# A change to a kernel

A Trainium2 kernel in Tile for eight cores. Each change is traced through the code before it is run; then its result is given, and at the end why.

## The inputs

From the reference program:

~~~python
D_MODEL = 1024
BATCH = 1
SEQ = 512
DEPTH = 1
ATTN_HEADS = 8
ATTN_HEAD_DIM = 64
ATTN_WIDTH = ATTN_HEADS * ATTN_HEAD_DIM
GMLP_GROUPS = 8
GMLP_GROUP_DIM = 64
GMLP_WIDTH = GMLP_GROUPS * GMLP_GROUP_DIM
MIX_WIDTH = ATTN_WIDTH + GMLP_WIDTH
IN_COLS = 3 * ATTN_WIDTH + 2 * GMLP_WIDTH
Q_BLOCK = 128
GMLP_CHUNK = 128
PEER_HEADS = 8
PEER_N_KEYS = 128
PEER_N_EXPERTS = PEER_N_KEYS * PEER_N_KEYS
PEER_QUERY_DIM = 256
PEER_HALF = PEER_QUERY_DIM // 2
PEER_TOPK = 16
PEER_TOKEN_BLOCK = 128
PLE_DIM = 256
LN_EPS = 1e-5
DEEPNORM_ALPHA = (2.0 * DEPTH) ** 0.25
DEEPNORM_BETA = (8.0 * DEPTH) ** -0.25
kernel_name = "hybrid_sb_attn_gmlp_peer_deepnorm"
_drawn_inputs = setup_float32
def setup_float32(seed: int = 0) -> dict:
    key = jax.random.key(0)
    ks = jax.random.split(key, 24)
    f32 = jnp.float32
    n = lambda k, shape, s: jax.random.normal(k, shape, f32) * s
    L = DEPTH
    return {
        "x": n(ks[0], (BATCH, SEQ, D_MODEL), 1.0),
        "p": n(ks[1], (DEPTH, BATCH, SEQ, PLE_DIM), 1.0),
        "w_in": n(ks[2], (L, D_MODEL, IN_COLS), D_MODEL ** -0.5),
        "attn_out_g": 1.0 + n(ks[3], (L, ATTN_WIDTH), 0.05),
        "gmlp_vn_g": 1.0 + n(ks[4], (L, GMLP_WIDTH), 0.05),
        "gmlp_vn_b": n(ks[5], (L, GMLP_WIDTH), 0.02),
        "gmlp_ws": n(ks[6], (L, GMLP_GROUPS, GMLP_CHUNK, GMLP_CHUNK), GMLP_CHUNK ** -0.5),
        "gmlp_bs": 1.0 + n(ks[7], (L, GMLP_GROUPS, GMLP_CHUNK), 0.1),
        "gmlp_out_g": 1.0 + n(ks[8], (L, GMLP_WIDTH), 0.05),
        "w_out": n(ks[9], (L, MIX_WIDTH, D_MODEL), MIX_WIDTH ** -0.5 * DEEPNORM_BETA),
        "ln1_g": 1.0 + n(ks[10], (L, D_MODEL), 0.05),
        "ln1_b": n(ks[11], (L, D_MODEL), 0.02),
        "peer_wq": n(ks[12], (L, D_MODEL, PEER_HEADS * PEER_QUERY_DIM), D_MODEL ** -0.5),
        "peer_subkeys": n(ks[13], (L, PEER_HEADS, 2, PEER_N_KEYS, PEER_HALF), PEER_HALF ** -0.5),
        "peer_u": n(ks[14], (L, PEER_N_EXPERTS, D_MODEL), D_MODEL ** -0.5),
        "peer_v": n(ks[15], (L, PEER_N_EXPERTS, D_MODEL), DEEPNORM_BETA),
        "ln2_g": 1.0 + n(ks[16], (L, D_MODEL), 0.05),
        "ln2_b": n(ks[17], (L, D_MODEL), 0.02),
        "ple_wproj": n(ks[18], (L, PLE_DIM, D_MODEL), PLE_DIM ** -0.5 * DEEPNORM_BETA),
        "ple_wgate": n(ks[19], (L, D_MODEL, D_MODEL), D_MODEL ** -0.5),
        "ple_bgate": n(ks[20], (L, D_MODEL), 0.02),
        "ln3_g": 1.0 + n(ks[21], (L, D_MODEL), 0.05),
        "ln3_b": n(ks[22], (L, D_MODEL), 0.02),
    }
def setup_float32(seed=0):
    import zlib
    import numpy as np
    out = dict(_drawn_inputs(seed))
    spreads = {}
    factors = {'gmlp_vn_b': 3.793, 'ln2_b': 2.969, 'ple_bgate': 29.207, 'ln3_b': 2.835}
    for name, (base, spread) in spreads.items():
        noise = np.random.default_rng([zlib.crc32(name.encode()), seed]).standard_normal(out[name].shape)
        drawn = base * np.exp(spread * noise) if base else spread * noise
        out[name] = __import__('jax').numpy.asarray(drawn.astype(out[name].dtype))
    for name, factor in factors.items():
        out[name] = (out[name] * factor).astype(out[name].dtype)
    return out
def setup_inputs():
    return {k: jnp.asarray(v).astype(jnp.bfloat16) for k, v in setup_float32(0).items()}
~~~

## The kernel

This version passes the check below. Parts that the changes do not touch are left out, as marked.

~~~python
from concourse import mybir
import concourse.bass as bass
BF = mybir.dt.bfloat16
F32 = mybir.dt.float32
F16 = mybir.dt.float16
I32 = mybir.dt.int32
ALU = mybir.AluOpType
ACT = mybir.ActivationFunctionType
RG = [list(range(8))]
CORES = ("core_a", "core_b", "hbm")
ALPHA = 2.0 ** 0.25
EPS = 1e-5
def input_shard_spec():
    return {
        "p": (None, None, CORES, None),
        "gmlp_vn_g": (None, CORES),
        "gmlp_vn_b": (None, CORES),
        "gmlp_ws": (None, CORES, None, None),
        "gmlp_bs": (None, CORES, None),
        "peer_wq": (None, None, CORES),
        "peer_subkeys": (None, CORES, None, None, None),
        "peer_u": (None, CORES, None),
        "peer_v": (None, CORES, None),
    }
def kernel(tc, ins, outs):
    nc = tc.nc
    out = outs[0]
    pid = nc.sync.partition_id()
    with tc.tile_pool(name="sb", bufs=1) as sb, tc.psum_pool(name="ps", bufs=1) as ps:
        with tc.manual_schedule():
            _body(tc, nc, ins, out, pid, sb, ps)
def _body(tc, nc, ins, out, pid, sb, ps):
    def T(shape, dt, name, **kw):
        return sb.tile(shape, dt, name=name, **kw)
    def P(shape, dt, name, tag, bufs):
        return ps.tile(shape, dt, name=name, tag=tag, bufs=bufs)
    def Z(shape, name, dt=F32):
        return P(shape, dt, name, "z", 4)
    def M(shape, name, dt=F32):
        return P(shape, dt, name, "m", 2)
    def TP(shape, name, dt=BF):
        return P(shape, dt, name, "tp", 2)
    dma = nc.sync.dma_start
    def power(o, i, e, n=1):
        nc.gpsimd.tensor_tensor(out=o, in0=i, in1=expo[e][:, 0:n], op=ALU.pow)
    def variance(nm, v, pst, eps=0.0):
        nc.vector.tensor_scalar(out=nm, in0=pst[:], scalar1=-1.0, scalar2=None, op0=ALU.mult)
        nc.vector.scalar_tensor_tensor(out=v, in0=pst[:, 0:1], scalar=nm[:, 0:1], in1=nm[:, 1:2], op0=ALU.mult, op1=ALU.subtract)
        if eps:
            nc.vector.tensor_scalar(out=v, in0=v, scalar1=eps, scalar2=None, op0=ALU.add)
    def moments(pst, pair, st, eps=True):
        if eps:
            nc.tensor.matmul(pst[:], onesf[:], epsr[:], start=True, stop=False)
        for i, t in enumerate(st):
            nc.tensor.matmul(pst[:], pair, t, start=not eps and i == 0, stop=i == len(st) - 1)
# ... lines 56 to 65 left out
    def load_x(tt):
        dma(out=xf[:, tt, :], in_=xs[tt * 128:tt * 128 + 128, :])
    def load_win(slot, seg):
        dma(out=win[:, :, slot, :], in_=w3[:, :, bass.ds(pid * 64 + seg * 512, 64)])
# ... lines 70 to 78 left out
    def load_wor(k, gs=(0, 1)):
        for g in gs:
            dma(out=wor[g * 64:g * 64 + 64, k:k + 2, :], in_=wo2[g, :, k:k + 2, :])
    def load_wor1(k, g):
        dma(out=wor[g * 64:g * 64 + 64, k, :], in_=wo2[g, :, k, :])
# ... lines 84 to 93 left out
    def load_u(lo, hi):
        for a in range(lo, hi):
            dma(out=un[a // 8][:, a % 8, :], in_=u3[:, a, :])
# ... lines 97 to 103 left out
    skn = T([128, 2, 128], BF, "skn", tag="skn")
    wqn = T([128, 8, 256], BF, "wqn", tag="oa1")
    def load_small():
        for dh in range(2):
            dma(out=x_nat[dh * 64:dh * 64 + 64, :], in_=xs[bass.ds(pid * 64, 64), dh * 512:dh * 512 + 512])
        dma(out=skn[:], in_=ins["peer_subkeys"][0, 0].rearrange("p n k -> n p k"))
    def load_wqn(k):
        wq3 = ins["peer_wq"][0].rearrange("(k p) c -> p k c", p=128)
        dma(out=wqn[:, k:k + 4, :], in_=wq3[:, k:k + 4, :])
    gdma = nc.gpsimd.dma_start
    rows = {}
    def load_rows(names):
        for nm, tag in names:
            r = T([128, 512], BF, "r_" + nm, tag=tag)
            for dh in range(2):
                dma(out=r[dh * 64:dh * 64 + 64, :], in_=ins[nm][0, dh * 512:dh * 512 + 512].partition_broadcast(64))
            rows[nm] = r
    def load_rows4(names):
        for nm, tag in names:
            r = T([128, 256], BF, "r_" + nm, tag=tag)
            for c in range(4):
                dma(out=r[c * 32:c * 32 + 32, :], in_=ins[nm][0, c * 256:c * 256 + 256].partition_broadcast(32))
            rows[nm] = r
# ... lines 127 to 142 left out
    expo = {-0.5: T([128, 4], F32, "expm")}
# ... lines 144 to 146 left out
    onesf = T([1, 128], F32, "onesf")
    nc.gpsimd.memset(onesf[:], 1.0)
    epsr = T([1, 2], F32, "epsr")
# ... lines 150 to 161 left out
    for i, nm in enumerate(("ln1_g", "ln1_b", "ln2_g", "ln2_b")):
# ... lines 163 to 168 left out
        sl = slice(h * 64, h * 64 + 64)
# ... lines 170 to 177 left out
    with tc.collective(replica_groups=RG, shared_outs=[t[:] for t in [stall, mixg, mixa] + x1A + [keyr]], sems=7) as cc:
        sems = list(cc.sems)
        def send(dst, src, **kw):
            s = sems.pop(0)
            inc = cc.remote_dma_broadcast_einops(dst, src, remote_sem=s, **kw)
            return lambda: cc.wait_inc(s, inc, acquire=[dst])
        pw = M([128, 512], "pw")
        def warm_up(n):
            for _ in range(n):
                nc.tensor.matmul(pw[:], warm[:, 0:128], warm[:], start=True, stop=True)
        def dummy(n):
            pd = TP([128, 512], "pd", F32)
            for _ in range(n):
                nc.tensor.matmul(pd[:], idb[:], wor[:, 0, 0:512], start=True, stop=True)
        warm_up(5)
        xT = T([128, 8, 512], BF, "xT", tag="gr01")
# ... lines 194 to 204 left out
        def natural(tt):
            for k in range(8):
                nc.tensor.matmul(psV[tt // 2][:, tt % 2, :], xT[:, k, tt * 128:tt * 128 + 128], win[:, k, 3:5, :], start=k == 0, stop=k == 7)
# ... lines 208 to 219 left out
        def gelu_v(i):
            nc.scalar.activation(er[:, 2 * i:2 * i + 2], psV[i][:, :, 64:128], ACT.Erf, scale=0.5 ** 0.5)
            for c in (2 * i, 2 * i + 1):
                nc.vector.scalar_tensor_tensor(out=gv[:, c], in0=er[:, c], scalar=1.0, in1=psV[i][:, c % 2, 64:128], op0=ALU.add, op1=ALU.mult, accum_out=gst[:, c, 0:1])
        def gelu_sq(i):
            for c in (2 * i, 2 * i + 1):
                nc.scalar.activation(gsq[:, c], gv[:, c], ACT.Square, scale=512.0 ** -0.5, accum_out=gst[:, c, 1:2])
        def score(i):
            w = 128 * i + 128
            z = Z([128, w], f"z{i}")
            nc.tensor.matmul(z[:], qT[0:64, i * 128:w], kT[0:64, 0:w], start=True, stop=False, skip_group_check=True)
            nc.tensor.matmul(z[:, i * 128:w], idb[:], zneg[:], start=False, stop=True, skip_group_check=True)
            nc.scalar.activation(om[:, i, 0:w], z[:], ACT.Sigmoid, scale=-1.0)
        def score3():
            for j in (1, 0):
                z = Z([128, 256], f"z3{j}")
                sl = slice(j * 256, j * 256 + 256)
                nc.tensor.matmul(z[:], qT[0:64, 384:512], kT[0:64, sl], start=True, stop=j == 0, skip_group_check=True)
                if j == 1:
                    nc.tensor.matmul(z[:, 128:256], idb[:], zneg[:], start=False, stop=True, skip_group_check=True)
                nc.scalar.activation(om[:, 3, sl], z[:], ACT.Sigmoid, scale=-1.0)
        def scan3():
            for j in (1, 0):
                sl = slice(j * 256, j * 256 + 256)
                nc.vector.tensor_tensor_scan(out=Rb[:, 3, sl][:, ::-1], data0=om[:, 3, sl][:, ::-1], data1=warm[:, 0:256], initial=1.0 if j else Rb[:, 3, 256:257], op0=ALU.mult, op1=ALU.max)
        at_ = T([128, 4, 512], F16, "at_", tag="gr2")
        def scan(i):
            w = 128 * i + 128
            nc.vector.tensor_tensor_scan(out=Rb[:, i, 0:w][:, ::-1], data0=om[:, i, 0:w][:, ::-1], data1=warm[:, 0:w], initial=1.0, op0=ALU.mult, op1=ALU.max)
        def diff(i, eng):
            w = 128 * i + 128
            eng.tensor_tensor(out=at_[:, i, 0:w], in0=Rb[:, i, 1:w + 1], in1=Rb[:, i, 0:w], op=ALU.subtract)
        pws = TP([128, 128], "pws")
        nc.tensor.transpose(pws[:], wsn[:], idb[:])
        pgo = TP([128, 8], "pgo")
        nc.tensor.transpose(pgo[:], gbo[:], idb[0:8, 0:8])
        wT = T([128, 128], BF, "wT")
# ... lines 257 to 262 left out
        scan(0)
        diff(0, nc.gpsimd)
        scan(1)
        diff(1, nc.gpsimd)
        gelu_v(0)
        score(2)
        natural(2)
        natural(3)
        scan(2)
        diff(2, nc.gpsimd)
        gelu_sq(0)
        nc.scalar.copy(vh[:, 0:2], psV[0][:, :, 0:64])
        gelu_v(1)
        score3()
        gelu_sq(1)
        def warm_up2(n):
            pd = Z([128, 512], "pd3")
            for _ in range(n):
                nc.tensor.matmul(pd[:], idb[:], wor[:, 0, 0:512], start=True, stop=True)
        aT = T([128, 4, 512], F16, "aT", tag="gr3")
        def av(i):
            pa = TP([128, 4, 128], f"pa{i}", F16)
            for j in range(i + 1):
                nc.tensor.transpose(pa[:, j], at_[:, i, j * 128:j * 128 + 128], idh[:])
            nc.scalar.copy(aT[:, 0:i + 1, i * 128:i * 128 + 128], pa[:, 0:i + 1])
        def half(ap, u):
            return ap.rearrange("p (r u t) -> p u r t", u=2, t=32)[:, u]
        def av2(i):
            for j in range(i + 1):
                for u in range(2):
                    nc.tensor.matmul(psO[u * 64:u * 64 + 64, i * 64:i * 64 + 64], vh[:, j, :], half(aT[:, j, i * 128:i * 128 + 128], u), start=j == 0, stop=j == i, skip_group_check=True)
        mixO = T([128, 256], F16, "mixO", tag="mixO")
        av(0)
        av(1)
        nc.scalar.copy(vh[:, 2:4], psV[1][:, :, 0:64])
        nc.scalar.preload_act_table(ACT.Gelu)
        rstall = send(stall[:], gst[:].rearrange("p a b -> p (a b)"), repeat="R p f -> S p R f")
# ... lines 300 to 309 left out
        for k in range(8):
            for u in range(2):
                nc.tensor.matmul(psB[u * 64:u * 64 + 64, :], win[:, k, 2, :], half(xT[:, k, :], u), start=k == 0, stop=k == 7)
        psO = M([128, 256], "psO")
        av(2)
        psG = Z([128, 256], "psG")
        def spatial_bias():
            for u in range(2):
                nc.tensor.matmul(psG[u * 64:u * 64 + 64, :], ones1[:], half(bsr[:], u).unsqueeze(1).to_broadcast([1, 4, 2, 32]), start=True, stop=False, skip_group_check=True)
            for u in range(2):
                nc.tensor.matmul(psG[u * 64:u * 64 + 64, :], vnb[:], half(wT[:], u).unsqueeze(1).to_broadcast([128, 4, 2, 32]), start=False, stop=False, skip_group_check=True)
        spatial_bias()
        psk = Z([128, 2, 128], "psk", BF)
        for pp in range(2):
            nc.tensor.transpose(psk[:, pp, :], skn[:, pp, :], idb[:])
        skT = T([128, 2, 128], BF, "skT", tag="skT")
        wqT = T([128, 2, 8, 128], BF, "wqT", tag="oa0")
        pqs = [Z([128, 8, 128], f"pq{pp}", BF) for pp in range(2)]
        def key_proj(ks):
            for pp in range(2):
                for k in ks:
                    nc.tensor.transpose(pqs[pp][:, k, :], wqn[:, k, pp * 128:pp * 128 + 128], idb[:])
# ... lines 332 to 335 left out
        gtot = T([128, 4, 2], F32, "gtot")
        nc.vector.tensor_reduce(out=gtot[:].rearrange("p a b -> p (a b)"), in_=stall[:].rearrange("p r f -> p f r"), axis=mybir.AxisListType.X, op=ALU.add)
        gvar = T([128, 4], F32, "gvar")
        nc.vector.scalar_tensor_tensor(out=gvar[:], in0=gtot[:, :, 0], scalar=1.0 / 512 ** 2, in1=gtot[:, :, 0], op0=ALU.mult, op1=ALU.mult)
        nc.vector.scalar_tensor_tensor(out=gvar[:], in0=gtot[:, :, 1], scalar=4 * EPS, in1=gvar[:], op0=ALU.add, op1=ALU.subtract)
        gmv = T([128, 4, 1], F32, "gmv")
        nc.vector.tensor_scalar(out=gmv[:], in0=gtot[:, :, 0:1], scalar1=1.0 / 512, scalar2=None, op0=ALU.mult)
        grs = T([128, 4], F32, "grs")
        power(grs[:], gvar[:], -0.5, 4)
        ax = T([128, 512], F32, "ax", tag="tg")
        nc.gpsimd.tensor_scalar(out=ax[:], in0=x_nat[:], scalar1=ALPHA, scalar2=None, op0=ALU.mult)
        diff(3, nc.vector)
        av(3)
# ... lines 349 to 354 left out
        for c in range(4):
            nc.vector.scalar_tensor_tensor(out=vlh[:, c], in0=gv[:, c], scalar=gmv[:, c], in1=vng[:], op0=ALU.subtract, op1=ALU.mult)
        for c in range(4):
            nc.vector.tensor_scalar(out=wTc[:, c], in0=wT[:], scalar1=grs[:, c:c + 1], scalar2=None, op0=ALU.mult)
        for c in range(4):
            for u in range(2):
                nc.tensor.matmul(psG[u * 64:u * 64 + 64, c * 64:c * 64 + 64], vlh[:, c, :], half(wTc[:, c], u), start=False, stop=c == 3, skip_group_check=True)
        nc.scalar.copy(mixO[:], psO[:])
        rma = send(mixa[0:64], mixO[:], rearrange="R (i p) (S t) -> S p R (i t)", sizes={"i": 2})
        mixT = T([128, 256], F16, "mixT", tag="fs3")
        def ft_mm(a, pool=Z):
            pu = pool([128, 8, 128], f"pu{a}", BF)
            for k in range(8):
                nc.tensor.transpose(pu[:, k, :], un[a // 8][:, a % 8, k * 128:k * 128 + 128], idb[:])
            return pu
        def ft_ev(a, pu, eng):
            (nc.vector.tensor_copy if eng == 0 else nc.scalar.copy)(un[a // 8][:, a % 8, :], pu[:].rearrange("p k b -> p (k b)"))
        def ft(a, eng):
            ft_ev(a, ft_mm(a, M), eng)
        nc.vector.tensor_copy(skT[:], psk[:])
        nc.scalar.copy(wqT[:, 0], pqs[0][:])
        rma()
        mix = (mixa, mixg)
# ... lines 378 to 382 left out
        st1 = [T([128, 2], F32, f"st1{i}") for i in range(2)]
        cols = [slice(i * 256, i * 256 + 256) for i in range(2)]
        def gain(g, i):
            sl = slice(g * 64, g * 64 + 64)
            lo, n = ((0, 2), (2, 2), (4, 4))[i]
            s4 = slice(lo, lo + n)
            nc.vector.tensor_tensor(out=mixs[sl, s4], in0=mix[g][sl, s4], in1=goT[sl, s4].unsqueeze(2).to_broadcast([64, n, 64]), op=ALU.mult)
        def square(g):
            sl = slice(g * 64, g * 64 + 64)
            nc.scalar.activation(msq[sl], mix[g][sl], ACT.Square)
        def proj(g, s):
            sl = slice(g * 64, g * 64 + 64)
            for dh in range(2):
                nc.tensor.matmul(psP[g][dh * 64:dh * 64 + 64, :], mixs[sl, s, :], wor[sl, s, dh * 512:dh * 512 + 512], start=s == 0, stop=s == 7)
        psS = Z([128, 2], "psS")
        def mean_sq():
            for dh in range(2):
                for s in range(8):
                    nc.tensor.matmul(psS[dh * 64:dh * 64 + 64, :], msq[:, s, :], oneselb[:], start=s == 0, stop=s == 7)
            nc.vector.tensor_scalar(out=rms[:], in0=psS[:], scalar1=EPS, scalar2=None, op0=ALU.add)
            power(rms[:], rms[:], -0.5, 2)
        nc.vector.tensor_mul(mixT[:], gu[:], psG[:])
        nc.vector.tensor_copy(wqT[:, 1], pqs[1][:])
# ... lines 406 to 410 left out
        rmg = send(mixg[64:128], mixT[:], rearrange="R (i p) (S t) -> S p R (i t)", sizes={"i": 2})
        pus = {a: ft_mm(a, TP) for a in range(2)}
        pgb = Z([128, 32], "pgb", BF)
        nc.tensor.transpose(pgb[:], gb[:], idb[0:32, 0:32])
# ... lines 415 to 432 left out
        for cl in cols:
            nc.vector.scalar_tensor_tensor(out=ax[:, cl], in0=psP[0][:, cl], scalar=rms[:, 0:1], in1=ax[:, cl], op0=ALU.mult, op1=ALU.add)
        for st, cl in zip(st1, cols):
            nc.vector.scalar_tensor_tensor(out=y1[:, cl], in0=psP[1][:, cl], scalar=rms[:, 1:2], in1=ax[:, cl], op0=ALU.mult, op1=ALU.add, accum_out=st[:, 0:1])
        wp = T([128, 8, 256], F16, "wp", tag="ga", bufs=2)
        pwps = []
        for k2 in range(4):
            pwp = Z([128, 2, 256], "pwp")
            for kk in range(2):
                for pp in range(2):
                    nc.tensor.matmul(pwp[:, kk, pp * 128:pp * 128 + 128], wqT[:, pp, k2 * 2 + kk, :], skT[:, pp, :], start=True, stop=True)
            pwps.append(pwp)
        def wp_ev(k2, eng):
            (nc.vector.tensor_copy if eng == 0 else nc.scalar.copy)(wp[:, k2 * 2:k2 * 2 + 2, :], pwps[k2][:])
        wp_ev(0, 1)
        sq = T([128, 512], BF, "sq", tag="sq")
        for st, cl in zip(st1, cols):
            nc.scalar.activation(sq[:, cl], y1[:, cl], ACT.Square, accum_out=st[:, 1:2])
        wp_ev(1, 0)
        for a in (2, 3):
            pus[a] = ft_mm(a, TP)
        pst = M([128, 2], "pst1", F32)
        moments(pst, pairm[:], [st[:] for st in st1])
        nm1 = T([128, 2], F32, "nm1")
        nvar1 = T([128, 1], F32, "nvar1")
        variance(nm1[:], nvar1[:], pst)
        rs1 = T([128, 1], F32, "rs1")
        power(rs1[:], nvar1[:], -0.5)
        ft_ev(2, pus[2], 1)
        wp_ev(2, 1)
# ... lines 463 to 467 left out
        for i in range(2):
            nc.vector.tensor_scalar(out=z1[:, i * 256:i * 256 + 256], in0=y1[:, i * 256:i * 256 + 256], scalar1=nm1[:, 0:1], scalar2=rs1[:], op0=ALU.add, op1=ALU.mult)
        ptx = [pool([128, 2, 64], f"ptx{c}", F16) for c, pool in enumerate((TP, TP, M, M))]
        for c in range(4):
            nc.tensor.transpose(ptx[c][:], z1[:, c * 128:c * 128 + 128], idh[:])
        x1T = [T([128, n, 64], F16, f"x1T{i}", tag=f"xxT{(2, 1, 0)[i]}") for i, n in enumerate((2, 2, 4))]
        rx = []
        def xk(k):
            dh, c = k // 4, k % 4
            return (c, dh) if c < 2 else (2, 2 * dh + c - 2)
        for i, chunk in enumerate(((0,), (1,), (2, 3))):
            for dh in range(2):
                for c in chunk:
# ... lines 481 to 483 left out
                    if c % 2 == 0:
                        nc.vector.tensor_scalar(out=dst, in0=ptx[c][:, dh], scalar1=g, scalar2=b, op0=ALU.mult, op1=ALU.add)
                    else:
                        nc.scalar.activation(dst, ptx[c][:, dh], ACT.Identity, bias=b, scale=g)
            rx.append(send(x1A[i][:], x1T[i][:], repeat="R p c t -> S p R c t"))
        KORD = (0, 4, 1, 5, 2, 3, 6, 7)
        for a, pool in ((7, Z), (8, TP), (9, TP), (10, M), (11, M)):
            pus[a] = ft_mm(a, pool)
        for a, eng in ((4, 0), (5, 1), (6, 0), (7, 0), (8, 0), (9, 1), (10, 0), (11, 1)):
            ft_ev(a, pus[a], eng)
        for w in rx:
            w()
        nc.gpsimd.iota(iorep[:], [[1, 128], [0, 16]], base=0, channel_multiplier=0, allow_small_or_imprecise_dtypes=True)
        dma(out=junk[0:1], in_=x1A[2][0:1, 0, 0, 0:8])
        load_u(12, 16)
        load_rows((("ln1_g", "rg"), ("ln1_b", "rb")))
        x1n = T([128, 512], F32, "x1n", tag="yy2")
        nc.gpsimd.tensor_tensor(out=x1n[:], in0=z1[:], in1=rows["ln1_g"][:], op=ALU.mult)
        nc.gpsimd.tensor_tensor(out=x1n[:], in0=x1n[:], in1=rows["ln1_b"][:], op=ALU.add)
        vw = [T([128, 8, 1024], BF, f"vw{i}", tag=f"vw{i}") for i in range(2)]
        for a in range(16):
            dma(out=vw[a // 8][:, a % 8, :], in_=v3[:, a, :])
        gh = T([128, 16, 8, 64], F16, "gh", tag="gh")
        def hstep(a):
            ph = Z([128, 512], "ph")
            for k in KORD:
                i, sl = xk(k)
                nc.tensor.matmul(ph[:], un[a // 8][:, a % 8, k * 128:k * 128 + 128], x1A[i][:, :, sl, :], start=k == 0, stop=k == 7)
            nc.scalar.activation(gh[:, a].rearrange("p r t -> p (r t)"), ph[:], ACT.Gelu)
        psc = [Z([128, 256], f"psc{i}") for i in range(4)]
        for k, tt in [(k, tt) for lo, hi in ((0, 2), (2, 4), (4, 8)) for tt in range(4) for k in KORD[lo:hi]]:
                i, sl = xk(k)
                for u in range(2):
                    nc.tensor.matmul(psc[tt][u * 64:u * 64 + 64, :], x1A[i][:, 2 * tt + u, sl, :], wp[:, k, :], start=k == 0, stop=k == 7)
        pk = T([128, 4, 2, 128], F32, "pk", tag="ob0")
        top = T([128, 4, 2, 16], F32, "top")
# ... lines 520 to 535 left out
        nc.vector.tensor_scalar(out=ia[:], in0=ti[:, :, 0, :], scalar1=127, scalar2=7, op0=ALU.bitwise_and, op1=ALU.logical_shift_left)
        nc.vector.tensor_scalar(out=ib[:], in0=ti[:, :, 1, :], scalar1=127, scalar2=None, op0=ALU.bitwise_and)
        mx = T([128, 4], F32, "mx")
        nc.vector.tensor_add(mx[:], top[:, :, 0, 0], top[:, :, 1, 0])
# ... lines 540 to 542 left out
        NC_ = 54
# ... lines 544 to 546 left out
        for i0, ni, nj in groups:
            for dst, s1, s2, op in ((cand, v1[:], top[:, :, 1, :], ALU.add), (code, ia[:], ib[:], ALU.bitwise_or)):
                nc.vector.tensor_tensor(
                    out=dst[:, :, o:o + ni * nj].rearrange("p h (i j) -> p h i j", i=ni),
# ... lines 551 to 560 left out
        def top16(dst, src, imm):
            tmp = T([128, 4, NC_], F32, "c2", tag="fs2")
            for p0 in (0, 2):
                for tt in (p0, p0 + 1):
                    nc.vector.max(out=dst[:, tt, 0:8], in_=src[:, tt])
                for tt in (p0, p0 + 1):
                    nc.vector.match_replace(out=tmp[:, tt], in_to_replace=dst[:, tt, 0:8], in_values=src[:, tt], imm_value=imm)
                for tt in (p0, p0 + 1):
                    nc.vector.max(out=dst[:, tt, 8:16], in_=tmp[:, tt])
# ... lines 570 to 581 left out
        nc.vector.tensor_scalar(out=abi[:, :, 0, :], in0=ki, scalar1=16383, scalar2=7, op0=ALU.bitwise_and, op1=ALU.logical_shift_right)
        nc.vector.tensor_scalar(out=abi[:, :, 1, :], in0=ki, scalar1=127, scalar2=None, op0=ALU.bitwise_and)
        graw = T([128, 4, 16], F32, "graw")
        nc.vector.tensor_scalar(out=graw[:].bitcast(I32), in0=ki, scalar1=-16384, scalar2=None, op0=ALU.bitwise_and)
        gz = T([128, 4], F32, "gz")
        nc.vector.tensor_reduce(out=gz[:], in_=graw[:], axis=mybir.AxisListType.X, op=ALU.add)
        nc.vector.reciprocal(gz[:], gz[:])
        keys = T([64, 4, 2, 3, 16], F16, "keys")
        for u in range(2):
            sl = slice(u * 64, u * 64 + 64)
            nc.vector.tensor_copy(keys[:, :, u, 0:2, :], abi[sl])
            nc.vector.tensor_mul(keys[:, :, u, 2, :], graw[sl], gz[sl].unsqueeze(2).to_broadcast([64, 4, 16]))
        rkey = send(keyr[:], keys[:].rearrange("p u w v k -> p (u w) (v k)"), rearrange="R q S f -> S q R f")
        rkey()
# ... lines 596 to 612 left out
    with tc.collective(replica_groups=RG, shared_outs=[Gr01[:], Gr[2], Gr[3], Frt[:], Ort[:], csb[0][:], csb[1][:]], sems=21) as cc:
        sems = list(cc.sems)
        kv = T([64, 3, 8, 16], F16, "kv", tag="kv")
        nc.vector.tensor_copy(kv[:], keyr[:].rearrange("p r (v k) -> p v r k", v=3))
        pkt = TP([128, 3, 64], "pkt", F16)
        for v in range(3):
            nc.tensor.transpose(pkt[:, v, :], kv[:, v].rearrange("p r k -> p (r k)"), idh[0:64, 0:64])
# ... lines 620 to 622 left out
        hstep(8)
        box = {}
        def cs1():
            gbp = T([128, 8, 2], F16, "gbp")
            for v in range(2):
                nc.vector.tensor_copy(gbp[:, :, v], gbT[:, 16 + 8 * v:24 + 8 * v])
            e2 = T([1, 2], BF, "e2")
            nc.vector.memset(e2[:, 0:1], 0.0)
            nc.vector.memset(e2[:, 1:2], 1.0)
            pcs = TP([128, 2], "pcs", F32)
            for k in range(8):
                nc.tensor.matmul(pcs[:], wgs[:, k, :], gbp[:, k, :], start=k == 0, stop=False)
            nc.tensor.matmul(pcs[:], bgr[:], e2[:], start=False, stop=True)
            csl = T([128, 2], F16, "csl")
            nc.scalar.mul(csl[:, 0:1], pcs[:, 0:1], 1.0 / 1024)
            nc.scalar.copy(csl[:, 1:2], pcs[:, 1:2])
            box["csl"] = csl
        def cs2():
            csl = box["csl"]
            pct = TP([1, 2, 128], "pct", F16)
            for v in range(2):
                nc.tensor.transpose(pct[:, v], csl[:, v:v + 1], idh[:])
            csr = T([1, 2, 128], F16, "csr")
            nc.scalar.copy(csr[:], pct[:])
            rcs = [send2(cc, sems, csb[v][:], csr[:, v], repeat="R p f -> S p R f") for v in range(2)]
            box["rcs"] = rcs
        rG = []
        nc.gpsimd.memset(selm[:], 0.0)
        nc.gpsimd.memset(redm[:], 0.0)
        pair4 = T([128, 128], F32, "pair4", tag="pairm")
        def selm_fill():
            for u in range(2):
                nc.vector.tensor_reduce(out=redm[:, u, u * 16:u * 16 + 16], in_=idb[:].rearrange("p (r q) -> p q r", r=8), axis=mybir.AxisListType.X, op=ALU.max)
            for c in range(4):
                sl = slice(c * 32, c * 32 + 32)
                nc.vector.tensor_scalar(out=pair4[sl, :].rearrange("p (c t) -> p c t", c=4), in0=idb[sl, sl].unsqueeze(1).to_broadcast([32, 4, 32]), scalar1=1.0 / 1024, scalar2=None, op0=ALU.mult)
            for nm in ("ln2_g", "ln2_b"):
                nc.vector.tensor_scalar(out=rows[nm][:], in0=rows[nm][:], scalar1=ALPHA, scalar2=None, op0=ALU.mult)
            for h in range(2):
                for c2 in range(2):
                    nc.vector.tensor_copy(selm[:, h, c2, :].rearrange("p (d c t) -> p d c t", d=2, c=2)[:, :, c2, :], idb[:].rearrange("p (d h t) -> p d h t", d=2, h=2)[:, :, h, :])
        x1h = T([128, 512], F16, "x1h", tag="zz")
        wpj = T([128, 2, 1024], BF, "wpj", tag="iorep")
        def make_at(tt, cuts, at=None):
            if at is None:
                rG[tt]()
                at = T([128, 16, 8, 16], F16, "at", tag="ga", bufs=2)
            grv = Gr[tt].rearrange("p r a t -> p a r t")
            for lo, hi in zip(cuts[:-1], cuts[1:]):
                nc.vector.tensor_tensor(out=at[:, lo:hi], in0=gh[:, lo:hi, :, tt * 16:tt * 16 + 16], in1=grv[:, lo:hi], op=ALU.mult)
            return at
        for tt in range(4):
            oa = T([128, 128, 16], F16, "oa", tag=f"oa{tt % 2}")
            ob = T([128, 128, 16], F16, "ob", tag=f"ob{tt % 2}")
            def bc(v):
                return kT3[:, v, tt * 16:tt * 16 + 16].unsqueeze(1).to_broadcast([128, 128, 16])
            nc.vector.tensor_tensor(out=oa[:], in0=iorep[:], in1=bc(0), op=ALU.is_equal)
            nc.vector.tensor_tensor(out=ob[:], in0=iorep[:], in1=bc(1), op=ALU.is_equal)
            nc.vector.tensor_tensor(out=oa[:], in0=oa[:], in1=bc(2), op=ALU.mult)
            gs = T([128, 8, 16, 16], F16, "gs", tag="ga", bufs=2)
            for q in range(4):
                pg = (TP if q % 2 == 0 else M)([128, 4, 128], "pg", F32)
                for t in range(4):
                    nc.tensor.matmul(pg[:, t, :], ob[:, :, q * 4 + t], oa[:, :, q * 4 + t], start=True, stop=True)
                nc.scalar.copy(gs[:].rearrange("p s a t -> p (s a) t")[:, :, q * 4:q * 4 + 4], pg[:].rearrange("p t a -> p a t"))
            rG.append(send2(cc, sems, Gr[tt], gs[:], rearrange="R p S a t -> S p R a t"))
            if tt == 3:
# ... lines 690 to 697 left out
        dma(out=wpj[:], in_=ins["ple_wproj"][0].rearrange("(k p) c -> p k c", p=128))
        make_at(0, (12, 15, 16), at0)
        rF = []
        def v_step(tt, at, hooks):
            last = tt == 3
            pf0 = Z([128, 512], "pf0")
            if last:
                pf1 = [Z([128, 256], f"pf1{i}") for i in range(2)]
            else:
                pf1 = [Z([128, 512], "pf1")]
            n1 = len(pf1)
            w1 = 512 // n1
            fs = T([128, 2, 512], F16, "fs", tag=f"fs{tt % 2}")
            def mm0(a):
                nc.tensor.matmul(pf0[:], at[:, a].rearrange("p r t -> p (r t)"), vw[a // 8][:, a % 8, 0:512], start=a == 0, stop=a == 15)
            def mm1(a):
                for i in range(n1):
                    nc.tensor.matmul(pf1[i][:], at[:, a].rearrange("p r t -> p (r t)"), vw[a // 8][:, a % 8, 512 + i * w1:512 + i * w1 + w1], start=a == 0, stop=a == 15)
            if last:
                for a in range(16):
                    mm0(a)
                    if a % 2 == 0 and a // 2 in hooks:
                        hooks[a // 2]()
                nc.scalar.copy(fs[:, 0], pf0[:])
                rF.append(send2(cc, sems, Frt[:, tt, 0:512], fs[:, 0], rearrange="R (S q) f -> S (R q) f"))
                for i in range(2):
                    for a in range(16):
                        nc.tensor.matmul(pf1[i][:], at[:, a].rearrange("p r t -> p (r t)"), vw[a // 8][:, a % 8, 512 + i * w1:512 + i * w1 + w1], start=a == 0, stop=a == 15)
                    nc.vector.tensor_copy(fs[:, 1, i * w1:i * w1 + w1], pf1[i][:])
                    rF.append(send2(cc, sems, Frt[:, tt, 512 + i * w1:512 + i * w1 + w1], fs[:, 1, i * w1:i * w1 + w1], rearrange="R (S q) f -> S (R q) f"))
            else:
                for a in range(16):
                    mm0(a)
                    mm1(a)
                    if a in hooks:
                        hooks[a]()
                nc.vector.tensor_copy(fs[:, 0], pf0[:])
                nc.scalar.copy(fs[:, 1], pf1[0][:])
                rF.append(send2(cc, sems, Frt[:, tt], fs[:].rearrange("p d f -> p (d f)"), rearrange="R (S q) f -> S (R q) f"))
        def wproj1():
            ppT = TP([128, 2, 64], "ppT")
            for k in range(2):
                nc.tensor.transpose(ppT[:, k, :], pn[:, k * 128:k * 128 + 128], idb[0:64, 0:64])
            pT = T([128, 2, 64], BF, "pT")
            nc.vector.tensor_copy(pT[:], ppT[:])
            return pT
        def gate_rows():
            for w in box["rcs"]:
                w()
            box["cm"] = T([128, 1024], F16, "cm", tag="oa0")
            rowd = nc.dram_tensor("gate_rows", [2, 1024], F16, kind="Internal")
            for v in range(2):
                dma(out=rowd[v:v + 1, :], in_=csb[v][:].rearrange("p r f -> p (r f)"))
            dma(out=box["cm"][:], in_=rowd[0, :].partition_broadcast(128))
            box["gbias"] = T([128, 256], F16, "gbias", tag="tg")
            for c in range(4):
                dma(out=box["gbias"][c * 32:c * 32 + 32, :], in_=rowd[1, c * 256:c * 256 + 256].partition_broadcast(32))
        pph = T([128, 2, 256], F16, "pph", tag="sq")
        def wproj2(pT, h):
            pps = M([128, 256], "pps")
            for k in range(2):
                for c in range(4):
                    nc.tensor.matmul(pps[c * 32:c * 32 + 32, :], pT[:, k, h * 32:h * 32 + 32], wpj[:, k, c * 256:c * 256 + 256], start=k == 0, stop=k == 1, tile_position=(0, c * 32))
            nc.scalar.mul(pph[:, h], pps[:], 0.5)
        class Tail:
            pass
        def t0(h):
            o = Tail()
            o.pr = M([128, 256], "pr")
            for c2 in range(2):
                nc.tensor.matmul(o.pr[:], selm[:, h, c2, :], x1h[:, c2 * 256:c2 * 256 + 256], start=c2 == 0, stop=False, skip_group_check=True)
            rF[2 * h]()
            add_f(o, h, 0, range(4), False)
            return o
        def add_f(o, h, u, cs, stop):
            for c in cs:
                nc.tensor.matmul(o.pr[c * 32:c * 32 + 32, :], redm[:, u, :], Frt[:, 2 * h + u, c * 256:c * 256 + 256], start=False, stop=stop, tile_position=(0, c * 32), skip_group_check=True)
        def t12(o):
            h = 1
            o.st = T([128, 2], F32, "stt1")
            o.y = T([128, 256], F16, "y21", tag="kv")
            o.xT = T([128, 2, 4, 32], F16, "x2T1", tag="xxT1")
            o.pgt = M([128, 256], "pgt")
            sq = T([128, 256], BF, "sqt", tag="skn")
            pts = {}
            def evac(sl):
                nc.vector.tensor_scalar(out=o.y[sl], in0=o.pr[sl], scalar1=1.0, scalar2=0.0, op0=ALU.mult, op1=ALU.add, accum_out=o.st[sl, 0:1])
                nc.scalar.activation(sq[sl], o.y[sl], ACT.Square, accum_out=o.st[sl, 1:2])
            def trans(c0, c1):
                sl = slice(c0 * 32, c1 * 32)
                pt = TP([128, 2, c1 - c0, 32], "ptt", F16)
                for cc_ in range(2):
                    nc.tensor.transpose(pt[:, cc_].rearrange("p c t -> p (c t)"), o.y[sl, cc_ * 128:cc_ * 128 + 128], idh[sl, sl])
                (nc.vector.tensor_copy if c0 == 0 else nc.scalar.copy)(o.xT[:, :, c0:c1, :], pt[:])
            def gate(ks):
                for k in ks:
                    for c in range(4):
                        nc.tensor.matmul(o.pgt[c * 32:c * 32 + 32, :], o.xT[:, k % 2, k // 2, :], wgf[:, k, c * 256:c * 256 + 256], start=k == 0, stop=k == 7, tile_position=(0, c * 32), skip_group_check=True)
            rF[3]()
            add_f(o, h, 1, range(2), True)
            rF[4]()
            add_f(o, h, 1, range(2, 3), True)
            evac(slice(0, 96))
            trans(0, 3)
            rF[5]()
            add_f(o, h, 1, range(3, 4), True)
            evac(slice(96, 128))
            gate(range(0, 4))
            stats(o, "1a")
            power(o.rs[:], o.nv[:], -0.5)
            trans(3, 4)
            gate(range(4, 8))
            wproj2(box["p"], 1)
            keep_warm(4)
        def t1(h, o):
            rF[2 * h + 1]()
            add_f(o, h, 1, range(4), True)
            o.st = T([128, 2], F32, f"stt{h}")
            o.y = T([128, 256], F16, f"y2{h}", tag=("mixO", "kv")[h])
            nc.vector.tensor_scalar(out=o.y[:], in0=o.pr[:], scalar1=1.0, scalar2=0.0, op0=ALU.mult, op1=ALU.add, accum_out=o.st[:, 0:1])
            sq = T([128, 256], BF, "sqt", tag="skn")
            nc.scalar.activation(sq[:], o.y[:], ACT.Square, accum_out=o.st[:, 1:2])
        def stats(o, nm):
            pst = TP([128, 2], "pstt", F32)
            moments(pst, pair4[:], [o.st[:]], nm[0] == "1")
            o.nm = T([128, 2], F32, f"nm{nm}")
            o.nv = T([128, 1], F32, f"nv{nm}")
            o.rs = T([128, 1], F32, f"rs{nm}")
            variance(o.nm[:], o.nv[:], pst, 0.0 if nm[0] == "1" else EPS)
        def t2(h, o):
            pt = TP([128, 2, 4, 32], "ptt", F16)
            for cc_ in range(2):
                nc.tensor.transpose(pt[:, cc_].rearrange("p c t -> p (c t)"), o.y[:, cc_ * 128:cc_ * 128 + 128], idh[:])
            o.xT = T([128, 2, 4, 32], F16, f"x2T{h}", tag=f"xxT{h}")
            nc.vector.tensor_copy(o.xT[:], pt[:])
        def t2s(h, o):
            stats(o, f"{h}a")
            power(o.rs[:], o.nv[:], -0.5)
        def t2b(h, o):
            o.pgt = M([128, 256], "pgt")
            for k in range(8):
                for c in range(4):
                    nc.tensor.matmul(o.pgt[c * 32:c * 32 + 32, :], o.xT[:, k % 2, k // 2, :], wgf[:, k, c * 256:c * 256 + 256], start=k == 0, stop=k == 7, tile_position=(0, c * 32), skip_group_check=True)
        def t3(h, o):
            o.z = T([128, 256], F32, f"z2{h}", tag=("e0", "e1")[h])
            nc.vector.scalar_tensor_tensor(out=o.z[:], in0=o.y[:], scalar=o.nm[:, 0:1], in1=rows["ln2_g"][:], op0=ALU.add, op1=ALU.mult)
            tg = T([128, 256], F32, f"tgt{h}", tag="x_nat")
            nc.vector.scalar_tensor_tensor(out=tg[:], in0=o.pgt[:], scalar=o.rs[:], in1=box["gbias"][:], op0=ALU.mult, op1=ALU.add)
            nc.scalar.activation(tg[:], tg[:], ACT.Tanh, scale=0.5)
            if h == 1:
                nc.scalar.preload_act_table_set("natural_log_exp_and_others")
            nc.vector.scalar_tensor_tensor(out=o.z[:], in0=o.z[:], scalar=o.rs[:], in1=rows["ln2_b"][:], op0=ALU.mult, op1=ALU.add)
            nc.vector.scalar_tensor_tensor(out=tg[:], in0=tg[:], scalar=1.0, in1=pph[:, h, :], op0=ALU.add, op1=ALU.mult)
            o.y3 = T([128, 256], F32, f"y3{h}", tag=("fs2", "fs3")[h])
            nc.vector.scalar_tensor_tensor(out=o.y3[:], in0=o.z[:], scalar=1.0, in1=tg[:], op0=ALU.mult, op1=ALU.add, accum_out=o.st[:, 0:1])
            nc.vector.scalar_tensor_tensor(out=o.z[:], in0=o.y3[:], scalar=1.0, in1=o.y3[:], op0=ALU.mult, op1=ALU.mult, accum_out=o.st[:, 1:2])
        def t4(h, o):
            stats(o, f"{h}b")
            if h == 0:
                power(o.rs[:], o.nv[:], -0.5)
            else:
                nc.scalar.activation(o.rs[:], o.nv[:], ACT.Ln)
                nc.scalar.activation(o.rs[:], o.rs[:], ACT.Exp, scale=-0.5)
            nc.vector.scalar_tensor_tensor(out=o.y3[:], in0=o.y3[:], scalar=o.nm[:, 0:1], in1=rows["ln3_g"][:], op0=ALU.add, op1=ALU.mult)
            ob_ = T([128, 256], BF, f"obt{h}", tag=("vlh", "skT")[h])
            nc.vector.scalar_tensor_tensor(out=ob_[:], in0=o.y3[:], scalar=o.rs[:], in1=rows["ln3_b"][:], op0=ALU.mult, op1=ALU.add)
            ov = out[0].rearrange("(r h t) (c f) -> h c t r f", r=8, h=2, c=4)
            n = 2 + 2 * h
            w = 128 // n
            rO = [send2(cc, sems, Ort[i * w:i * w + w, h], ob_[i * w:i * w + w], repeat="R p f -> S p R f") for i in range(n)]
            for i in range(n):
                rO[i]()
                for c in range(4 * i // n, 4 * (i + 1) // n):
                    dma(out=ov[h, c], in_=Ort[c * 32:c * 32 + 32, h])
        wgf = wgt[:].rearrange("p k c -> p (k c)").bitcast(F16).rearrange("p (k c) -> p k c", k=8)
        def fold_gate(k0):
            for k in range(k0, k0 + 4):
                nc.vector.scalar_tensor_tensor(out=wgf[:, k, :], in0=wgt[:, k, :], scalar=gbT[:, 16 + k:17 + k], in1=box["cm"][:], op0=ALU.mult, op1=ALU.subtract)
        nxt = {}
        nc.scalar.preload_act_table(ACT.Tanh)
        for tt in range(4):
            if tt < 3:
                nxt[tt + 1] = make_at(tt + 1, (0, 8, 16))
            hooks = {}
            if tt == 0:
                selm_fill()
                hooks[0] = gate_rows
                hooks[12] = lambda: fold_gate(0)
            if tt == 1:
                hooks[2] = lambda: box.__setitem__("p", wproj1())
                hooks[3] = lambda: fold_gate(4)
                hooks[8] = lambda: wproj2(box["p"], 0)
                hooks[12] = lambda: box.__setitem__("t", t0(0))
            if tt == 2:
                hooks[4] = lambda: t1(0, box["t"])
                hooks[7] = lambda: t2(0, box["t"])
                hooks[8] = lambda: t2s(0, box["t"])
                hooks[10] = lambda: t2b(0, box["t"])
                hooks[13] = lambda: t3(0, box["t"])
            if tt == 3:
                hooks[2] = lambda: t4(0, box["t"])
            v_step(tt, at0 if tt == 0 else nxt[tt], hooks)
        def keep_warm(n):
            pd = Z([128, 512], "pd2")
            for _ in range(n):
                nc.tensor.matmul(pd[:], idb[:], vw[0][:, 0, 0:512], start=True, stop=True)
        o = t0(1)
        t12(o)
        t3(1, o)
        t4(1, o)
def send2(cc, sems, dst, src, **kw):
    s = sems.pop(0)
    inc = cc.remote_dma_broadcast_einops(dst, src, remote_sem=s, **kw)
    return lambda: cc.wait_inc(s, inc, acquire=[dst])
~~~

## The check

Each version is built for the chip and then run in the instruction-level simulator with its race detector on. The run must end, and the outputs must be finite and agree with the reference within bounds. A version can fail by a data race, a semaphore race, a deadlock, NaN or inf, wrong values, a read of memory that it has not written, or a refusal by the build. The simulator fills memory that was never written with NaN and refuses most reads of bytes that still belong to an earlier tile. Tile gives a tile its slot at its first write; tiles of one tag take their slots in the order in which the code first writes them, while other ready work may be reordered; a deadlock over slots is found when the kernel is built.

## Change 1, to the kernel above

~~~diff
--- before.py
+++ after.py
@@ -722,6 +722,8 @@
                 rF.append(send2(cc, sems, Frt[:, tt, 0:512], fs[:, 0], rearrange="R (S q) f -> S (R q) f"))
                 for i in range(2):
                     for a in range(16):
+                        if (i, a) in hooks:
+                            hooks[i, a]()
                         nc.tensor.matmul(pf1[i][:], at[:, a].rearrange("p r t -> p (r t)"), vw[a // 8][:, a % 8, 512 + i * w1:512 + i * w1 + w1], start=a == 0, stop=a == 15)
                     nc.vector.tensor_copy(fs[:, 1, i * w1:i * w1 + w1], pf1[i][:])
                     rF.append(send2(cc, sems, Frt[:, tt, 512 + i * w1:512 + i * w1 + w1], fs[:, 1, i * w1:i * w1 + w1], rearrange="R (S q) f -> S (R q) f"))
@@ -772,43 +774,50 @@
         def add_f(o, h, u, cs, stop):
             for c in cs:
                 nc.tensor.matmul(o.pr[c * 32:c * 32 + 32, :], redm[:, u, :], Frt[:, 2 * h + u, c * 256:c * 256 + 256], start=False, stop=stop, tile_position=(0, c * 32), skip_group_check=True)
-        def t12(o):
-            h = 1
+        def t12a(o):
             o.st = T([128, 2], F32, "stt1")
             o.y = T([128, 256], F16, "y21", tag="kv")
+            o.sq = T([128, 256], BF, "sqt", tag="skn")
+            rF[3]()
+            add_f(o, 1, 1, range(2), True)
+            rF[4]()
+            add_f(o, 1, 1, range(2, 3), True)
+            evac(o, slice(0, 96))
+        def evac(o, sl):
+            nc.vector.tensor_scalar(out=o.y[sl], in0=o.pr[sl], scalar1=1.0, scalar2=0.0, op0=ALU.mult, op1=ALU.add, accum_out=o.st[sl, 0:1])
+            nc.scalar.activation(o.sq[sl], o.pr[sl], ACT.Square, accum_out=o.st[sl, 1:2])
+        def t12(o):
             o.xT = T([128, 2, 4, 32], F16, "x2T1", tag="xxT1")
             o.pgt = M([128, 256], "pgt")
-            sq = T([128, 256], BF, "sqt", tag="skn")
-            pts = {}
-            def evac(sl):
-                nc.vector.tensor_scalar(out=o.y[sl], in0=o.pr[sl], scalar1=1.0, scalar2=0.0, op0=ALU.mult, op1=ALU.add, accum_out=o.st[sl, 0:1])
-                nc.scalar.activation(sq[sl], o.y[sl], ACT.Square, accum_out=o.st[sl, 1:2])
             def trans(c0, c1):
                 sl = slice(c0 * 32, c1 * 32)
                 pt = TP([128, 2, c1 - c0, 32], "ptt", F16)
                 for cc_ in range(2):
                     nc.tensor.transpose(pt[:, cc_].rearrange("p c t -> p (c t)"), o.y[sl, cc_ * 128:cc_ * 128 + 128], idh[sl, sl])
-                (nc.vector.tensor_copy if c0 == 0 else nc.scalar.copy)(o.xT[:, :, c0:c1, :], pt[:])
+                nc.scalar.copy(o.xT[:, :, c0:c1, :], pt[:])
             def gate(ks):
                 for k in ks:
                     for c in range(4):
                         nc.tensor.matmul(o.pgt[c * 32:c * 32 + 32, :], o.xT[:, k % 2, k // 2, :], wgf[:, k, c * 256:c * 256 + 256], start=k == 0, stop=k == 7, tile_position=(0, c * 32), skip_group_check=True)
-            rF[3]()
-            add_f(o, h, 1, range(2), True)
-            rF[4]()
-            add_f(o, h, 1, range(2, 3), True)
-            evac(slice(0, 96))
             trans(0, 3)
+            gate(range(6))
             rF[5]()
-            add_f(o, h, 1, range(3, 4), True)
-            evac(slice(96, 128))
-            gate(range(0, 4))
-            stats(o, "1a")
-            power(o.rs[:], o.nv[:], -0.5)
+            add_f(o, 1, 1, range(3, 4), True)
+            evac(o, slice(96, 128))
             trans(3, 4)
-            gate(range(4, 8))
+            negvar(o, "1a")
+            nc.gpsimd.scalar_tensor_tensor(out=o.rs[:], in0=o.nv[:], scalar=-1.0, in1=expo[-0.5][:, 0:1], op0=ALU.mult, op1=ALU.pow)
+            gate(range(6, 8))
             wproj2(box["p"], 1)
             keep_warm(4)
+        def negvar(o, nm):
+            pst = TP([128, 2], "pstt", F32)
+            moments(pst, pair4[:], [o.st[:]])
+            o.nm = T([128, 1], F32, f"nm{nm}")
+            o.nv = T([128, 1], F32, f"nv{nm}")
+            o.rs = T([128, 1], F32, f"rs{nm}")
+            nc.vector.scalar_tensor_tensor(out=o.nv[:], in0=pst[:, 0:1], scalar=pst[:, 0:1], in1=pst[:, 1:2], op0=ALU.mult, op1=ALU.subtract)
+            nc.vector.tensor_scalar(out=o.nm[:], in0=pst[:, 0:1], scalar1=-1.0, scalar2=None, op0=ALU.mult)
         def t1(h, o):
             rF[2 * h + 1]()
             add_f(o, h, 1, range(4), True)
@@ -852,11 +861,12 @@
             nc.vector.scalar_tensor_tensor(out=o.y3[:], in0=o.z[:], scalar=1.0, in1=tg[:], op0=ALU.mult, op1=ALU.add, accum_out=o.st[:, 0:1])
             nc.vector.scalar_tensor_tensor(out=o.z[:], in0=o.y3[:], scalar=1.0, in1=o.y3[:], op0=ALU.mult, op1=ALU.mult, accum_out=o.st[:, 1:2])
         def t4(h, o):
-            stats(o, f"{h}b")
             if h == 0:
+                stats(o, "0b")
                 power(o.rs[:], o.nv[:], -0.5)
             else:
-                nc.scalar.activation(o.rs[:], o.nv[:], ACT.Ln)
+                negvar(o, "1b")
+                nc.scalar.activation(o.rs[:], o.nv[:], ACT.Ln, scale=-1.0)
                 nc.scalar.activation(o.rs[:], o.rs[:], ACT.Exp, scale=-0.5)
             nc.vector.scalar_tensor_tensor(out=o.y3[:], in0=o.y3[:], scalar=o.nm[:, 0:1], in1=rows["ln3_g"][:], op0=ALU.add, op1=ALU.mult)
             ob_ = T([128, 256], BF, f"obt{h}", tag=("vlh", "skT")[h])
@@ -896,12 +906,14 @@
                 hooks[13] = lambda: t3(0, box["t"])
             if tt == 3:
                 hooks[2] = lambda: t4(0, box["t"])
+                hooks[0, 8] = lambda: box.__setitem__("t1", t0(1))
+                hooks[1, 13] = lambda: t12a(box["t1"])
             v_step(tt, at0 if tt == 0 else nxt[tt], hooks)
         def keep_warm(n):
             pd = Z([128, 512], "pd2")
             for _ in range(n):
                 nc.tensor.matmul(pd[:], idb[:], vw[0][:, 0, 0:512], start=True, stop=True)
-        o = t0(1)
+        o = box["t1"]
         t12(o)
         t3(1, o)
         t4(1, o)
~~~

### Trace

1. The diff, in order.
 - Hunk 1: in `v_step`'s last branch, tuple hooks `(i, a)` run before each `pf1[i]` matmul.
 - Hunk 2: `t12` is split. `t12a` creates `o.st`, `o.y` (tag `kv`) and `o.sq` (tag `skn`), waits `rF[3]` and `rF[4]`, and adds c = 0..2. `evac` squares from `o.pr` (PSUM). Every `trans` copy goes to ScalarE, and `gate` is cut 6 + 2. `rs` comes from a gpsimd `scalar_tensor_tensor`. The new `negvar` makes `nm` [128,1] and `nv`.
 - Hunk 3: `t4(1)` uses `negvar`, then `Ln` with `scale=-1.0`.
 - Hunk 4: hooks `[0, 8]` (t0(1)) and `[1, 13]` (t12a); `o = box["t1"]`.

2. Do the hook keys collide? In the first loop, `a // 2 in hooks` tests integers 0..7, and only 2 matches, at a = 4. In the second, (0,0) to (0,7) match nothing, (0,8) calls t0(1), (1,13) calls t12a, and (1,15) matches nothing. The integer key 2 is never equal to a tuple. Each hook therefore runs once. `evac`, `negvar` and `t12a` are all defined before the loop that calls `v_step`.

3. Are the `rF` entries present? tt = 0..2 append indices 0, 1, 2. In tt = 3 the send of `fs[:, 0]` appends 3, the end of i = 0 appends 4, and the end of i = 1 appends 5. At (0,8) t0 calls `rF[2]`, which exists. At (1,13) t12a calls `rF[3]` and `rF[4]`, which both exist. `rF[5]` is called in t12, after the loop. Columns: c = 0,1 read 0:512 (send 3), c = 2 reads 512:768 (send 4), c = 3 reads 768:1024 (send 5). Each read follows its own wait.

4. Can cores wait on each other in a cycle? At (1,13) TensorE needs all cores' send 4. That send needs i = 0's sixteen matmuls and its vector copy, both ahead of (1,13) on every core. In i = 0 only t0(1) intervenes, and it needs send 2 from tt = 2. Send 5 follows the early `evac` on VectorE, which needs sends 3 and 4, not send 5. No core's send 3 or 4 depends on another core's send 5, so the chain ends.

5. PSUM tags. Tag `m` has two slots, and the tail's order is pps(0), pr(0), pgt(0), pr(1), pgt(1), pps(1). With slots x and y alternating: pps(0) x, pr(0) y, pgt(0) x, pr(1) y, pgt(1) x, pps(1) y. pr(1) needs pr(0)'s readers, which are in t1 at tt = 2. pgt(1) needs t3(0), also at tt = 2. pps(1) needs pr(1)'s readers, and the last is `evac(o, slice(96, 128))`, issued before `wproj2`. No wait points forward. The `pf1` tiles are in tag `z`, so the open pr group shares no bank with them.

6. Does the partial `evac` read unfinished sums? Rows 0:96 are the quadrants of c = 0, 1, 2, each closed by its own add. Quadrant 3 is still open, and its later add has `start=False`, so it clears no bits. VectorE and ScalarE now both read `o.pr`'s bank. The Trainium skill's PSUM page makes even two reads a collision, but both engines read one tile, and Tile's same-bank tracking serializes such a pair. This closes.

7. SBUF tags: `o.y` takes `kv`, whose key tile was read by the `pkt` transposes long before tt = 3. `o.sq` takes `skn`, whose previous tile is t1(0)'s scratch from tt = 2. Both predecessors are finished with in earlier program order.

8. Are the gate inputs written? `gate(range(6))` reads `xT[:, k % 2, k // 2]`, so k // 2 is 0, 1, 2, all from `trans(0, 3)`. k = 6, 7 read index 3, from `trans(3, 4)`, issued before `gate(range(6, 8))`. The accumulation still starts at k = 0 and stops at k = 7. Fine.

9. Sign of the statistics. The old `variance` gives pst0·(−pst0) + pst1, the positive variance, with epsilon supplied by `moments`. `negvar` intends pst0·pst0 − pst1, its negative. Then −1·nv to the power −0.5, and `Ln(-nv)` followed by `Exp(-0.5·)`, give the same reciprocal root. `nm` is now [128,1], and its readers in t3 and t4 take `0:1`. The algebra and shapes agree.

10. Are `negvar`'s operands legal? The line is `nc.vector.scalar_tensor_tensor(out=o.nv[:], in0=pst[:, 0:1], scalar=pst[:, 0:1], in1=pst[:, 1:2], ...)`, and `pst = TP([128, 2], "pstt", F32)` is a PSUM tile. The scalar is a pointer scalar and does not count. `in0` and `in1` are both tensor inputs, and both lie in PSUM. The Trainium skill's PSUM page allows a VectorE instruction at most one PSUM tensor input; given two, the chip reads the second as zeros without an error. The replaced `variance` obeys this: it first writes `nm` to SBUF, then uses `in0=pst[:, 0:1]` with `in1=nm[:, 1:2]`. The printed lines with a PSUM operand, such as `in0=er[:, c] ... in1=psV[...]` and `tensor_mul(mixT[:], gu[:], psG[:])`, pair it with SBUF.

11. What follows if the build lets it through? With the second input zero, nv = mean². The gpsimd line then raises −mean² to −0.5, and `t4` takes the logarithm of −mean². Both are NaN for a nonzero mean. `negvar` runs unconditionally for "1a" and "1b", so every core meets it. A refusal by an operand check would come before that.

12. Remaining operands: the gpsimd `scalar_tensor_tensor` reads `o.nv` and `expo`, both SBUF, so the no-PSUM rule for that engine holds. The Trainium skill does not say whether GpSimd takes that two-op form with `pow`. The `Ln` input is SBUF, with an immediate scale.

13. Weighing: hooks, waits, slots, gate order and signs all close. The one break is two PSUM tensor inputs in one vector instruction, present on every schedule. An operand rule is met first at the build, so a refusal is forecast; NaN is the fallback if it is only modelled, and a pass remains possible if neither build nor simulator applies the rule.

Verdict before the run: the build refuses it (chance of passing: 32 in 100).

### Result

The version was refused by the build.

~~~text
ValueError: I-1790: Engine Pool is invalid for TensorScalarPtr instruction. Must be DVE. A scalar_tensor_tensor runs only on the Vector engine (DVE), and the compiler refuses the program. Use nc.vector.scalar_tensor_tensor
~~~

## Trying a fix

The message names Pool and a scalar_tensor_tensor, which must run on DVE. The only printed one outside VectorE is the line that change 1 added in `t12`: `nc.gpsimd.scalar_tensor_tensor(out=o.rs[:], ...)`, which negates `o.nv` and raises it to -0.5. `power` already raises on Pool through a `tensor_tensor`, but it needs a positive input, so a negation of `o.nv` is put before it, here on VectorE. Moving the fused line unchanged would put `pow` on another engine, a form printed nowhere else. The early refusal also leaves the slip of step 10 in place: `negvar` gives one vector instruction `pst` for both `in0` and `in1`. Writing both negated moments to SBUF first gives (-m)(-m) + (-s) = m*m - s, the same negated variance, without a PSUM operand.

~~~diff
--- before.py
+++ after.py
@@ -807,5 +807,6 @@
             trans(3, 4)
             negvar(o, "1a")
-            nc.gpsimd.scalar_tensor_tensor(out=o.rs[:], in0=o.nv[:], scalar=-1.0, in1=expo[-0.5][:, 0:1], op0=ALU.mult, op1=ALU.pow)
+            nc.vector.tensor_scalar(out=o.nv[:], in0=o.nv[:], scalar1=-1.0, scalar2=None, op0=ALU.mult)
+            power(o.rs[:], o.nv[:], -0.5)
             gate(range(6, 8))
             wproj2(box["p"], 1)
@@ -814,9 +815,9 @@
             pst = TP([128, 2], "pstt", F32)
             moments(pst, pair4[:], [o.st[:]])
-            o.nm = T([128, 1], F32, f"nm{nm}")
+            o.nm = T([128, 2], F32, f"nm{nm}")
             o.nv = T([128, 1], F32, f"nv{nm}")
             o.rs = T([128, 1], F32, f"rs{nm}")
-            nc.vector.scalar_tensor_tensor(out=o.nv[:], in0=pst[:, 0:1], scalar=pst[:, 0:1], in1=pst[:, 1:2], op0=ALU.mult, op1=ALU.subtract)
-            nc.vector.tensor_scalar(out=o.nm[:], in0=pst[:, 0:1], scalar1=-1.0, scalar2=None, op0=ALU.mult)
+            nc.vector.tensor_scalar(out=o.nm[:], in0=pst[:], scalar1=-1.0, scalar2=None, op0=ALU.mult)
+            nc.vector.scalar_tensor_tensor(out=o.nv[:], in0=o.nm[:, 0:1], scalar=o.nm[:, 0:1], in1=o.nm[:, 1:2], op0=ALU.mult, op1=ALU.add)
         def t1(h, o):
             rF[2 * h + 1]()
~~~

No scalar_tensor_tensor remains on Pool, and `negvar` reads PSUM through one tensor input. `t12` hands `power` a positive variance, while `t4` still cancels the sign with `scale=-1.0`. Each `nm` tile returns to two columns, the shape that passed before, so space should hold. Slots, hooks and waits stay as traced. What remains is a further fault hidden by the early refusal, most likely in the moved hooks or the earlier `evac`. Chance of passing: 84 in 100.

The patched version passed the check.

The pass confirms that the Pool instruction was the only thing the check required mending beyond the `negvar` lines patched with it. It does not show whether the check refuses two PSUM inputs, since the `negvar` hunk was not run alone, and the patched version was not run on a chip. The patch cures the build fault. It gives up the fused negation for one more VectorE instruction; `nc.gpsimd.tensor_scalar`, used for `ax`, could negate on Pool instead.

## Why change 1 failed

The rule that decides the case comes from the message: a `scalar_tensor_tensor` is an instruction of the Vector engine alone, whatever memory its operands lie in. Before the change, `variance` formed the positive variance on VectorE and `power` needed only a Pool `tensor_tensor` with `pow`. The change folded a factor of -1 into the power, and that is what called for the fused form.

On a chip. The build refuses this version, so no program exists and nothing reaches a chip.

The trace in hindsight. The forecast of a refusal came true, but for another reason: step 10 blamed `negvar`'s vector instruction with two PSUM inputs, which the message does not mention. Step 12 had the right instruction and left its engine open; the result settles that doubt.

Step 13 is false in "The one break is two PSUM tensor inputs": the Pool `scalar_tensor_tensor` is a break too, and the reported one.

Step 10's reading matches the Trainium skill's PSUM page, but no run tested whether the build or simulator objects to that pair. The patched version does not have it: it writes `o.nm` from `pst` and forms `o.nv` from SBUF alone. Step 11's NaN is likewise untested. Step 9's epsilon rests on left-out lines that fill `epsr`.

To carry over. When a change moves a fused operation to another engine or adds one there, check that the instruction itself is allowed on that engine, and not only that its operands lie in memory the engine can reach. Here Pool took `tensor_tensor` with `pow`, but not `scalar_tensor_tensor`.
